# A change to a kernel

A Trainium2 kernel in raw Bass. Each change is traced through the code before it is run; then its result is given, and at the end why.

## The inputs

From the reference program:

~~~python
D_MODEL = 1024
BATCH = 1
SEQ = 128
DEPTH = 2
DEC_BATCH = 1
DEC_SEQ = 256
PAST_LEN = 128
GRID_W = 64
N_A_LAYERS = (DEPTH + 1) // 2
N_C_LAYERS = DEPTH // 2
MIX_W = D_MODEL
A_W = MIX_W // 2
HD_A = 64
H_A = A_W // HD_A
W_LORA = 64
A_LORA = 64
G_LORA = 128
A_COLS = 3 * A_W + 2 * W_LORA + 2 * A_LORA + G_LORA
B_W = MIX_W - A_W
H_B = 4
GD_B = B_W // H_B
CHUNK = 128
AB_COLS = A_COLS + 2 * B_W
CONV_W = 31
CONV_HALF = CONV_W // 2
N_KEYS = 128
N_EXPERTS = N_KEYS * N_KEYS
PEER_HEADS = 8
PEER_TOPK = 16
D_QUERY = 256
D_HALF = D_QUERY // 2
PEER_BLOCK = 128
EPS = 1e-6
LN_EPS = 1e-5
GN_EPS = 64e-5
kernel_name = 'hybrid_rwkv7_gmlp_conformer_peer_dit_step'
~~~

The reference program's inputs, by name, type and shape:

~~~text
x_prompt: float32 [1, 128, 1024]
x_sample: float32 [1, 256, 1024]
state_rwkv: float32 [1, 1, 2, 8, 64, 64]
c: float32 [1, 1024]
c_ctx: float32 [1024]
w_mod: float32 [2, 1024, 6144]
b_mod: float32 [2, 6144]
norm1: float32 [2, 1024]
norm2: float32 [2, 1024]
norm_f: float32 [1024]
w_in_ab: float32 [1, 1024, 2944]
mu_a: float32 [1, 1920]
w0: float32 [1, 2, 512]
w2: float32 [1, 2, 64, 512]
a0: float32 [1, 2, 512]
a2: float32 [1, 2, 64, 512]
g2: float32 [1, 128, 512]
k_k: float32 [1, 512]
k_a: float32 [1, 512]
r_k: float32 [1, 512]
lnx_g: float32 [1, 512]
lnx_b: float32 [1, 512]
lnv_g: float32 [1, 512]
lnv_b: float32 [1, 512]
w_s: float32 [1, 4, 128, 128]
b_s: float32 [1, 4, 128]
w_out_ab: float32 [1, 1024, 1024]
w_pw1: float32 [1, 1024, 2048]
b_pw1: float32 [1, 2048]
conv_k: float32 [1, 31, 1024]
conv_b: float32 [1, 1024]
lnc_g: float32 [1, 1024]
lnc_b: float32 [1, 1024]
w_pw2: float32 [1, 1024, 1024]
b_pw2: float32 [1, 1024]
w_query: float32 [2, 1024, 2048]
sub_keys: float32 [2, 2, 128, 128]
expert_u: float32 [2, 16384, 1024]
expert_v: float32 [2, 16384, 1024]
~~~

## The kernel

This version passes the check below. Parts that the changes do not touch are left out, as marked.

~~~python
from contextlib import ExitStack
import numpy as np
import concourse.bass as bass
from concourse import mybir
P = 128
D = 1024
DC = D // P
T_CTX, T_LAT = 128, 256
T = T_CTX + T_LAT
GROUPS = ((0, T_CTX), (T_CTX, T))
A_W = 512
HEAD = 64
NP_ = A_W // P
A_CH = 15
IN_CH = 23
CHUNK = 64
NCH = T // CHUNK
TS = T + 1
LAT0 = T_CTX + 1
CONV_W, HALO = 31, 15
# ... lines 21 to 29 stand in the diff
IN_SPLIT = 3
QT = 4
JQ = NK // QT
GRP = T // JQ
# ... lines 34 to 48 left out
SMALL = [
    ("ident", 128), ("mean_d", 128), ("iota", 128), ("zeros", 128), ("b_mod", 96), ("norm1", 16), ("norm2", 16),
    ("norm_f", 8), ("b_pw1", 16), ("conv_k", 8 * CONV_W), ("conv_b", 8), ("lnc_g", 8), ("lnc_b", 8), ("b_pw2", 8),
    ("sk", 2 * 2 * P), ("cvec", 16), ("sel", 4),
]
MIXER = [
    ("mean_p", 128), ("head_sum", 128), ("head_mean", 128), ("strict", 128), ("incl", 128), ("bands", 12 * 64),
    ("eye64", 64), ("keep", 2 * TS), ("pick", 128), ("mu", 15), ("w0", 8), ("a0", 8), ("k_k", 4), ("k_a", 4),
# ... lines 57 to 60 left out
def offsets(entries):
    at, out = 0, {}
    for name, n in entries:
        out[name] = (at, n)
        at += n
# ... lines 66 to 72 stand in the diff
    POS[_part] = _at
# ... lines 74 to 80 stand in the diff
START = [("q", j) for j in range(16)] + [("u", j) for j in range(JQ)]
N_START = len(START)
ROUTED = N_START - 3
PHASES = (
# ... lines 85 to 94 left out
        self.eng, self.sem, self.n = eng, sem, 0
# ... lines 96 to 136 left out
for _k, _d, _s in ((6, 0, 0), (7, 0, 2), (9, 1, 0)):
    for _q in range(4):
        MOD_STEP[RW_AT[(_d, "US"[_q % 2], _s + _q // 2)]] = (_k, _q)
for _k, _d, _s in ((6, 0, 2), (9, 1, 2)):
# ... lines 141 to 147 left out
def build_trunk(nc, x_t, small_d, mixer_d, w_tiles, e_u, e_v, y_t, s_new):
    ctx = ExitStack()
    with ctx:
        def sb(name, cols, dt=F32):
            return ctx.enter_context(nc.sbuf_tensor(name, [P, cols], dt))
        def sem(name):
            return ctx.enter_context(nc.semaphore(name))
        x_sb = sb("x_sb", DC * T)
        x3 = x_sb[:, :].rearrange("p (c t) -> p c t", t=T)
        ring = sb("ring", RING * D)
        small = sb("small", NSMALL)
        modv = sb("modv", 192)
        scale = sb("scale", 2 * 2 * 16)
        epsb = sb("epsb", 4)
        iota_h = sb("iota_h", P, F16)
        IN_AT = 20032
        MROW = D
        ARENA = 44096 - NMIXER - DC * T - 4
        with ExitStack() as mixers:
            h_sb = mixers.enter_context(nc.sbuf_tensor("h_sb", [P, DC * T + 4], F32))
            smallm = mixers.enter_context(nc.sbuf_tensor("smallm", [P, NMIXER], F32))
            arena = mixers.enter_context(nc.sbuf_tensor("arena", [P, ARENA], F32))
        with ExitStack() as parts:
            parts.enter_context(nc.sbuf_tensor("before_parts", [P, DC * T + 4 + NMIXER + IN_AT], F32))
            in_split = parts.enter_context(nc.sbuf_tensor("in_split", [P, IN_SPLIT * 2 * D], F32R))
            in_h = parts.enter_context(nc.sbuf_tensor("in_h", [P, 2 * DC * T], F32R))
        assert IN_AT + IN_SPLIT * 2 * D + 2 * DC * T <= ARENA - MROW
        in_hp = in_h[:, :].rearrange("p (x c t) -> p x c t", x=2, t=T)
        h3 = h_sb[:, 0:DC * T].rearrange("p (c t) -> p c t", t=T)
        split = sb("split", SPLIT * 2 * D, F32R)
# ... lines 178 to 190 left out
        bank = [halves[i // 4][:, i % 4 * 512:i % 4 * 512 + 512] for i in range(8)]
# ... lines 192 to 194 left out
        def sm(name, a=0, b=None):
            buf, at = (small, SM) if name in SM else (smallm, MX)
            o, n = at[name]
            return buf[:, o + a:o + (n if b is None else b)]
        def ar(o, n):
            assert o + n <= ARENA, (o, n)
            return arena[:, o:o + n]
# ... lines 202 to 207 stand in the diff
        tile_used = sem("split_tile_used")
        hi_ready = sem("tile_rounded")
        lo_ready = sem("tile_rest_ready")
        s_mixer = sem("mixer_consts_landed")
        row_ready = sem("mod_rows_evacuated")
# ... lines 213 to 230 left out
        mod_ready = sem("mod_scale_ready")
# ... lines 232 to 258 left out
        st_mm = sem("stat_products")
# ... lines 260 to 268 left out
        conv_act = sem("conv_activated")
        gm_norm = sem("gmlp_normed")
        out_used = sem("expert_out_added")
        res_done = sem("residual_added")
        ln_ready = sem("conv_inverse_root_ready")
        ln_spread = sem("conv_inverse_root_spread")
# ... lines 275 to 282 stand in the diff
        q_evac = sem("q_evacuated")
        s_mm = sem("scores_product")
        s_evac = sem("scores_evacuated")
        s_free = sem("scores_used")
# ... lines 287 to 298 left out
        sq3 = ar(0, 3072).rearrange("p (c t) -> p c t", t=T)
        root = ar(3072, T)
        rstd = ar(3072 + T, T)
        o = 0
        zs = ar(o, A_CH * TS).rearrange("p (c t) -> p c t", t=TS); o += A_CH * TS
        ZP = o
        zp = ar(o, A_CH * (TS + 2)).rearrange("p (c t) -> p c t", t=TS + 2)
        GM = ZP + A_CH * (TS + 2)
        gu = ar(GM, 4 * T).rearrange("p (c t) -> p c t", t=T)
        gv = ar(GM + 1536, 4 * T).rearrange("p (c t) -> p c t", t=T)
        gc = ar(GM + 3072, 4 * T).rearrange("p (c t) -> p c t", t=T)
        gs = ar(GM + 4608, 4 * T).rearrange("p (c t) -> p c t", t=T)
        gtok = ar(GM + 6144, 12 * P)
        yb = h_sb[:, 1540:1540 + 4 * T].rearrange("p (c t) -> p c t", t=T)
        kdsum = h_sb[:, 0:1540].rearrange("p (c t) -> p c t", t=TS)
        zshift = ar(GM + 7680, 2 * TS).rearrange("p (c t) -> p c t", t=TS)
        o = ZP
        def take(n):
            nonlocal o
            r = ar(o, n)
            o += n
            return r
        def c4(a):
            return a.rearrange("p (c t) -> p c t", t=TS)
# ... lines 323 to 327 left out
        xs_, us_ = ar(lt_o + 1536, 512), ar(lt_o + 1536 + 512, 512)
        tmp1, tmp2, tmp3 = (c4(ar(lt_o + i * 1540, 1540)) for i in range(3))
# ... lines 330 to 339 left out
        ya3 = ar(ZP + 1540, 4 * T)
        zc = ar(0, DC * NROW * ROWP).rearrange("p (c r t) -> p c r t", c=DC, t=ROWP)
        CO = DC * NROW * ROWP
        acc = ar(CO, DC * T).rearrange("p (c t) -> p c t", t=T)
        acq = ar(CO + 3072, DC * T).rearrange("p (c t) -> p c t", t=T)
        accs = ar(CO + 6144, DC * T).rearrange("p (c t) -> p c t", t=T)
        lroot = ar(CO + 9216 + T, T)
# ... lines 347 to 353 stand in the diff
        oh_i = hot_i[:, :].rearrange("p (s t i) -> p s t i", s=2, i=P)
        oh_j = hot_j[:, :].rearrange("p (t j) -> p t j", j=JQ)
        oh_g = hot_g[:, :].rearrange("p (t y j) -> p t y j", t=GRP, y=2)
        routeT = routes_t[:, :].rearrange("p (k t u) -> p k t u", t=T, u=2)
# ... lines 358 to 366 left out
        def take(n):
# ... lines 368 to 370 left out
            assert o <= 2 * QW
# ... lines 372 to 389 left out
        ge = take(T).rearrange("p (b h k) -> p b h k", b=3, k=16)
        gsum = take(24).rearrange("p (b h k) -> p b h k", b=3, k=1)
        routes = take(3 * T).rearrange("p (k b x) -> p k b x", k=3, b=3)
        mrow = arena[:, ARENA - MROW:ARENA]
# ... lines 394 to 401 stand in the diff
            return bank[4 + g if g < 3 else 3]
        def norm_bufs(which):
            return ((sq3, h3, root, rstd), (psq, ph, proot, prstd), (fsq, ph, proot, prstd))[which]
        def row(a, m):
            return a[:, m, :].rearrange("p (r t) -> p r t", t=ROW)
        block = ctx.enter_context(nc.Block())
        @block.sync
        def _(sp):
            def put(n, src, free, count):
                if free is not None:
                    sp.wait_ge(free, count)
                sl = n % RING
                sp.dma_start(ring[:, sl * D:(sl + 1) * D], src).then_inc(w_land[sl], 16)
            def load(n, src):
                m = n - RING
                if m < 0:
                    put(n, src, None, 0)
                elif m < N_DENSE0:
                    put(n, src, dense_used, dense(m))
                elif m < POS["pw1"]:
                    put(n, src, lo_ready, m - N_DENSE0 + 1)
                elif m < POS["peer1"]:
                    put(n, src, dense_used, dense(m))
                else:
                    put(n, src, lo_ready, SEQ_TILES + m - POS["peer1"] + 1)
            def experts(l, wq):
                base = POS["peer%d" % l]
                E0 = SEQ_TILES * l
                for k, (kind, j) in enumerate(START):
                    load(base + k, w_tiles[wq + j] if kind == "q" else e_u[l, j])
                for first, uq, vq, _ in PHASES:
                    kinds = [(e_u, uq)] * (uq is not None) + [(e_v, vq)] * (vq is not None)
                    steps = 4 // len(kinds)
                    with sp.Fori(0, JQ // steps) as it:
                        for k in range(4):
                            src, q = kinds[k % len(kinds)]
                            j = val(it, steps, q * JQ + k // len(kinds))
                            put(base + first + k, src[l, bass.ds(j, 1), :, :].rearrange("o i d -> (o i) d"),
                                lo_ready, val(it, 4, E0 + first + k - RING + 1))
            sp.dma_start(small[:, :], small_d).then_inc(s_small, 16)
# ... lines 442 to 450 stand in the diff
                    sp.dma_start(smallm[:, half:], mixer_d[:, half:]).then_inc(s_mixer, 16)
            sp.wait_ge(rw_evV, RW_EV[RW_AT[(1, "S", 1)]][1])
            for d in range(2):
                sp.dma_start(s_new[d].rearrange("q p i -> p q i"), sm("s0", d * 256, (d + 1) * 256)
                             .rearrange("p (q i) -> p q i", i=HEAD)).then_inc(s_out, 16)
            experts(0, T_Q0)
            for n in range(POS["pw1"], POS["peer1"]):
                load(n, w_tiles[n - POS["pw1"] + T_PW1])
            experts(1, T_Q1)
            for c in range(0, DC, 2):
                sp.wait_ge(y_ready, c + 2)
                sp.dma_start(y_t.rearrange("(c p) t -> p c t", p=P)[:, c:c + 2], ph[:, c:c + 2]).then_inc(s_out, 16)
            sp.wait_ge(s_out, 16 * (2 + DC // 2))
        @block.gpsimd
        def _(pool):
            pool.memset(zp[:, :, 0:1], 0.0).then_inc(pool_init, 1)
            pool.memset(zp[:, :, T_CTX + 1:T_CTX + 2], 0.0).then_inc(pool_init, 1)
            pool.memset(zp[:, :, TS + 1:TS + 2], 0.0).then_inc(pool_init, 1)
            pool.memset(epsb[:, 0:1], EPS * (32.0 / D) ** 2).then_inc(pool_init, 1)
            pool.memset(epsb[:, 1:2], LN_EPS / 16).then_inc(pool_init, 1)
            pool.memset(epsb[:, 2:3], GN_EPS).then_inc(pool_init, 1)
            pool.memset(epsb[:, 3:4], LN_EPS * (32.0 / D) ** 2).then_inc(pool_init, 1)
            def rests(l):
                n0, e0 = POS["peer%d" % l], SEQ_TILES * l
                def rest(k, i=0):
                    r, p_ = (n0 + k) % RING, (e0 + k) % SPLIT
                    pool.wait_ge(hi_ready, val(i, 4, e0 + k + 1))
                    pool.tensor_tensor(split[:, (2 * p_ + 1) * D:(2 * p_ + 2) * D], ring[:, r * D:(r + 1) * D],
                                       split[:, 2 * p_ * D:(2 * p_ + 1) * D].bitcast(F32), ALU.subtract)\
# ... lines 480 to 487 left out
                with pool.Fori(0, POOL_TILES // 4 - 1) as it:
                    for k in range(4, 8):
                        rest(k, it)
            for m in range(IN_CH):
# ... lines 492 to 496 left out
                r, o = (POS["in"] + m) % RING * D, m % IN_SPLIT * 2 * D
                pool.wait_ge(in_hi, m + 1)
                pool.tensor_tensor(in_split[:, o + D:o + 2 * D], ring[:, r:r + D], in_split[:, o:o + D].bitcast(F32),
                                   ALU.subtract).then_inc(in_lo, 1)
# ... lines 501 to 525 stand in the diff
            def round_tile(l, e, it=None):
                n = POS["peer%d" % l] + e
                r, p_ = n % RING, (SEQ_TILES * l + e) % SPLIT
                i = 0 if it is None else it
                act.wait_ge(w_land[r], val(i, 16, 16 * (n // RING + 1)))
                act.wait_ge(tile_used, val(i, 4, SEQ_TILES * l + e + 1))
                act.activation(split[:, 2 * p_ * D:(2 * p_ + 1) * D], ring[:, r * D:(r + 1) * D], ACT.Copy)\
                   .then_inc(hi_ready, 1)
            def in_round(m):
                n = POS["in"] + m
                act.wait_ge(w_land[n % RING], 16 * (n // RING + 1))
                o = m % IN_SPLIT * 2 * D
                act.activation(in_split[:, o:o + D], ring[:, n % RING * D:(n % RING + 1) * D], ACT.Copy)\
                   .then_inc(in_hi, 1)
            def norm_act(l, which, ready=None, count=None):
                u = norm_n[0]
                norm_n[0] += 1
                sq3, h3, root = norm_bufs(which)[:3]
# ... lines 544 to 547 left out
                act.wait_ge(ss_ready, u + 1)
                act.activation(root[:, 0:TQ], bank[0][:, 0:TQ], ACT.Sqrt, bias=epsb[:, 0:1], scale=(32.0 / D) ** 2)\
                   .then_inc(rt_ready, 1)
                if (l, which) == (0, 0):
# ... lines 552 to 561 stand in the diff
                        for e in range(EARLY):
                            round_tile(l, e)
                    for c in range(DC):
                        act.wait_ge(xn_ready, DC * u + c + 1)
                        a, b = GROUPS[1]
                        act.activation(h3[:, c, a:b], sq3[:, c, a:b], ACT.Identity,
                                       scale=scale5[:, l, which, c, 1:2],
                                       bias=mod4[:, l, 24 * which + c, 1:2]).then_inc(h_ready, 1)
                        if (l, which) == (0, 0):
                            act.wait_ge(h_ready, c + 1)
                            act.activation(in_hp[:, 0, c], h3[:, c], ACT.Copy).then_inc(in_h_hi, 1)
                        if which == 1:
                            act.wait_ge(h_ready, DC * (2 * l + 1) + c + 1)
                            act.activation(hp4[:, 0, c], ph[:, c], ACT.Copy).then_inc(hi_h, 1)
# ... lines 576 to 581 left out
            for m in range(IN_CH):
                act.wait_ge(dense_used, dense(POS["in"] + m))
                if m + IN_SPLIT < IN_CH:
                    in_round(m + IN_SPLIT)
                ps = bank[m % 4]
                if m < A_CH:
                    st.mark(act.activation(zp[:, m, 1:1 + T_CTX], ps[:, 0:T_CTX], ACT.Copy))
                    act.activation(zp[:, m, 1 + LAT0:1 + TS], ps[:, T_CTX:T], ACT.Copy).then_inc(z_evac, 1)
                else:
                    dst = gu[:, m - 15, :] if m < 19 else gv[:, m - 19, :]
                    act.activation(dst, ps[:, 0:T], ACT.Copy).then_inc(z_evac, 1)
# ... lines 593 to 595 left out
            act.wait_ge(st_mm, 8)
            act.activation(gs[:, 0, :], bank[4][:, 0:T], ACT.Sqrt, bias=epsb[:, 1:2], scale=1.0 / 16).then_inc(st_rt, 1)
            for g in range(4):
                act.wait_ge(gm_t, g + 1)
                act.activation(gtok[:, g * T:(g + 1) * T], bank[g][:, 0:T], ACT.Copy).then_inc(gm_te, 1)
            mod_evac(2)
            act.wait_ge(zs_ready, A_CH)
# ... lines 603 to 607 left out
            mod_evac(3)
            act.wait_ge(kk_ss, 4)
            act.activation(tmp1[:, 0, :], bank[4][:, 0:TS], ACT.Sqrt).then_inc(kk_rt, 1)
            for d in range(2):
# ... lines 612 to 625 left out
                act.activation(rt_, tmp3, ACT.Exp, scale=-DECAY).then_inc(ex_ready, 1)
                act.activation(kt_, tmp3, ACT.Exp, scale=DECAY).then_inc(ex_ready, 1)
                act.wait_ge(lw_sum, 2 * d + 2)
                act.activation(at_, tmp1, ACT.Exp, scale=-DECAY).then_inc(ex_ready, 1)
                mod_evac((5, 8)[d])
                for j, (dd, name, g, e) in enumerate(RW_JOBS):
# ... lines 632 to 651 left out
                    if name in ("X", "U"):
                        w = 256 * len(SCAN[d][g])
                        act.activation(dst[:, 0:w], ps[:, 0:w], ACT.Copy).then_inc(rw_evA, 1)
                    else:
                        act.activation(dst, ps[:, :], ACT.Copy).then_inc(rw_evA, 1)
# ... lines 657 to 660 left out
            for p in range(4):
                act.wait_ge(st_mm, 12 + p + 1)
                act.activation(gmean[:, p, :], bank[4 + p][:, 0:TS], ACT.Sqrt, bias=epsb[:, 2:3]).then_inc(st_rt, 1)
            norm_act(0, 1, res_done, lambda c: c + 1)
            def peer_act(l):
# ... lines 666 to 668 left out
                for e, (kind, j) in enumerate(START):
                    act.wait_ge(tile_used, E0 + e + 1 + SPLIT)
                    if kind == "q":
                        if j >= 2:
                            act.wait_ge(s_mm, 16 * l + j - 1)
                        act.activation(q_sb[:, j % 2, :], bank[j % 2][:, 0:T], ACT.Copy).then_inc(q_evac, 1)
# ... lines 675 to 688 left out
                for first, uq, vq, gq_ in PHASES:
# ... lines 690 to 692 left out
                    def coef_hi(i, s):
                        v = val(i, steps, V0 + vq * JQ + s)
                        sl = s % 2
                        act.activation(cp4[:, sl, 0, :],
                                       buf4[:, vq % 2, bass.ds(val(i, steps, s), 1), :].rearrange("p o t -> p (o t)"),
                                       ACT.Copy).then_inc(chi, 1)
                    def body(i, last):
                        for s in range(steps):
                            e = first + w * s
                            if uq is not None:
# ... lines 703 to 705 left out
                                round_tile(l, e + SPLIT, it=i)
                                ub = 6 if vq is not None else (6, 5)[s % 2]
                                act.activation(buf4[:, uq % 2, bass.ds(val(i, steps, s), 1), :]
# ... lines 709 to 711 left out
                            if vq is not None:
                                if not (last and s == steps - 1):
                                    coef_hi(i, s + 1)
                                if not (last and vq == QT - 1):
                                    act.wait_ge(tile_used, val(i, 4, E0 + e + 1 + SPLIT))
                                    round_tile(l, e + SPLIT, it=i)
# ... lines 718 to 723 left out
                    with act.Fori(0, n - 1) as it:
                        body(it, False)
                    body(n - 1, True)
                for b in range(3):
                    for hf in range(2):
                        act.activation(otok[:, b, hf * 512:(hf + 1) * 512], bank[2 * b + hf][:, :], ACT.Copy)\
                           .then_inc(out_evac, 1)
            def scores(l, j):
# ... lines 732 to 734 left out
                act.activation(sc_sb[:, j % 2, :, :], bank[2 + j % 2][:, 0:T].rearrange("p (b k) -> p b k", k=P),
                               ACT.Copy).then_inc(s_evac, 1)
            peer_act(0)
            norm_act(1, 0, out_used, lambda c: 2 * c + 2)
            for m in range(8):
                act.wait_ge(dense_used, dense(POS["pw1"] + 2 * m + 1))
                act.activation(glug[:, m % 2, :], bank[2 * (m % 2) + 1][:, 0:T], ACT.Sigmoid,
                               bias=sm("b_pw1", 8 + m, 9 + m)).then_inc(glu_g, 1)
                act.wait_ge(glu_done, m + 1)
                act.activation(zc[:, m, 0, HALO + ROW:ROWP], zc[:, m, 1, HALO:2 * HALO], ACT.Copy)\
# ... lines 745 to 760 stand in the diff
                act.activation(acq[:, c, :], accs[:, c, :], ACT.Square).then_inc(act_ready, 1)
# ... lines 762 to 772 stand in the diff
                    act.wait_ge(res_done, DC + m - 1)
                act.activation(pw2t[:, m % 2, :], bank[m % 4][:, 0:T], ACT.Identity,
                               bias=sm("b_pw2", m, m + 1)).then_inc(pw2_ev, 1)
            norm_act(1, 1, res_done, lambda c: DC + c + 1)
            peer_act(1)
            norm_act(0, 2, out_used, lambda c: 16 + 2 * c + 2)
        @block.tensor
        def _(pe):
            norm_n = [0]
            def landed(n):
                pe.wait_ge(w_land[n % RING], 16 * (n // RING + 1))
            def wt(n, c):
                o = (n % RING) * D + c * P
                return ring[:, o:o + P]
            def norm_pe(which=0):
                sq3 = norm_bufs(which)[0]
                u = norm_n[0]
                norm_n[0] += 1
                for c in range(DC):
                    pe.wait_ge(sq_ready, DC * u + c + 1)
                    for g in range(4):
                        mm = pe.matmul(bank[0][32 * g:32 * g + 32, 0:TQ], sm("mean_d", 0, 32),
                                       sq3[:, c, TQ * g:TQ * g + TQ], start=(c == 0), stop=(c == DC - 1),
                                       skip_group_check=True)
                mm.then_inc(ss_ready, 1)
            def norm_spread(which=0):
                rstd = norm_bufs(which)[3]
# ... lines 800 to 805 left out
            def linear(n, out, rhs, ready=None, before=0):
                landed(n)
                for c in range(DC):
                    if ready is not None:
                        pe.wait_ge(ready, before + c + 1)
                    mm = pe.matmul(out, wt(n, c), rhs[c], start=(c == 0), stop=(c == DC - 1))
                mm.then_inc(dense_used, 1)
            hs = [h3[:, c, :] for c in range(DC)]
            pe.sem_inc(tok_mm, 2)
            pe.sem_inc(tile_used, SPLIT)
            pe.wait_ge(silc_ready, 1)
            def mod_step(k, q):
# ... lines 818 to 825 stand in the diff
                    landed(POS["mod%d" % k] + c)
                for c in (2 * q, 2 * q + 1):
                    n = POS["mod%d" % k] + c
                    for hf in range(2):
                        o = (n % RING) * D + hf * 512
                        g = 32 * (hf + 2 * (c % 2))
                        mm = pe.matmul(mod_bank(k)[g:g + 2, :], sil3[:, c, :], ring[:, o:o + 512],
                                       start=False, stop=True, skip_group_check=True)
                    mm.then_inc(dense_used, 1)
# ... lines 835 to 840 stand in the diff
                    pe.wait_ge(mod_added, k)
                for c in range(8):
                    o = MOD_COL + 2 * c
                    r, hf = (k % 2) * 512 + c % 4 * P, c // 4
                    mm = pe.matmul(bank[7][:, o:o + 2], mrow[:, r:r + P], sm("sel", 2 * hf, 2 * hf + 2),
# ... lines 846 to 855 stand in the diff
                    pe.wait_ge(z_evac, m - 3)
                pe.wait_ge(in_lo, m + 1)
                for c in range(DC):
                    if m == 0:
                        pe.wait_ge(in_h_lo, c + 1)
                    for x, y in PARTS:
                        o = (m % IN_SPLIT * 2 + x) * D + c * P
                        mm = pe.matmul(bank[m % 4][:, 0:T], in_split[:, o:o + P], in_hp[:, y, c, :],
                                       start=(c == 0 and x == 0 and y == 0), stop=(c == DC - 1 and x == 1))
                mm.then_inc(dense_used, 1)
            pe.wait_ge(z_evac, IN_CH)
            pe.wait_ge(s_mixer, 32)
            for g in range(4):
                pe.matmul(bank[g][:, 0:T], sm("mean_p"), gv[:, g, :], start=True, stop=True).then_inc(st_mm, 1)
            for g in range(4):
                pe.wait_ge(act_ready, g + 1)
                pe.matmul(bank[4][32 * g:32 * g + 32, 0:T], sm("mean_p", 0, 32), gs[:, g, :], start=True, stop=True,
                          skip_group_check=True).then_inc(st_mm, 1)
            pe.wait_ge(st_in, 4)
            mod_step(2, 0)
# ... lines 876 to 879 left out
            for g in range(4):
                pe.wait_ge(gm_norm, g + 1)
                for b in range(3):
                    mm = pe.transpose(bank[g][:, b * P:(b + 1) * P], gc[:, g, b * P:(b + 1) * P], sm("ident"))
                mm.then_inc(gm_t, 1)
                if g < 3:
                    mod_step(2, g + 1)
            for g in range(4):
                pe.wait_ge(gm_te, g + 1)
                pe.matmul(half_bank(g)[:, 0:T].rearrange("p (b t) -> p b t", t=P), sm("keep", 1, 2)[0:1].to_broadcast([1, P]),
                          sm("b_s", g * P, (g + 1) * P)[0:1].unsqueeze(1).to_broadcast([1, 3, P]), start=True,
                          stop=False, skip_group_check=True)
                for b in range(3):
                    mm = pe.matmul(half_bank(g)[:, b * P:(b + 1) * P], gtok[:, g * T + b * P:g * T + (b + 1) * P],
                                   sm("w_sT", g * P, (g + 1) * P), start=False, stop=True, skip_group_check=True)
                mm.then_inc(gm_mm, 1)
                if g == 1:
                    mod_turn(2)
                if g == 2:
                    mod_step(3, 0)
            for q in range(1, 4):
                mod_step(3, q)
            pe.wait_ge(act_ready, 7)
            pe.wait_ge(gm_ev, 4)
            for p in range(4):
                pe.matmul(bank[4][32 * p:32 * p + 32, 0:TS], sm("head_sum", 48, 80), tmp2[:, p, :], start=True,
                          stop=True, skip_group_check=True).then_inc(kk_ss, 1)
            mod_turn(3)
# ... lines 908 to 913 left out
            for d in range(2):
# ... lines 915 to 943 left out
                for j, (dd, name, g, e) in enumerate(RW_JOBS):
# ... lines 945 to 959 left out
                    if name in ("X", "U", "S", "Y"):
                        s = g
                        for ci, (chain, c) in enumerate(SCAN[d][s]):
                            which = 0 if chain == "lat" else 1
# ... lines 964 to 1040 left out
            for p in range(4):
                pe.matmul(bank[p][:, 0:TS], sm("head_mean"), ysum[:, p, :], start=True, stop=True).then_inc(st_mm, 1)
            pe.wait_ge(act_ready, 8)
            for p in range(4):
                pe.matmul(bank[4 + p][:, 0:TS], sm("head_mean"), gq[:, p, :], start=True, stop=True)\
                  .then_inc(st_mm, 1)
            pe.wait_ge(sc_ready, 3)
            for p in range(4):
                pe.matmul(bank[p][:, 0:TS], sm("head_sum"), tmp0[:, p, :], start=True, stop=True).then_inc(kk_ss, 1)
# ... lines 1050 to 1059 left out
            for m in range(RING):
# ... lines 1061 to 1065 left out
                mm.then_inc(dense_used, 1)
# ... lines 1067 to 1072 left out
            def peer_pe(l):
# ... lines 1074 to 1116 left out
                for first, uq, vq, gq_ in PHASES:
# ... lines 1118 to 1147 left out
                    def values(e, sl):
                        for b in range(3):
                            for hf in range(2):
                                for x, y in PARTS:
                                    mm = pe.matmul(bank[2 * b + hf][:, :], cp4[:, sl, x, b * P:(b + 1) * P],
                                                   part(e, y, hf * 512, (hf + 1) * 512), start=False, stop=True,
                                                   skip_group_check=True)
                        mm.then_inc(tile_used, 1)
                    def body(i):
                        for s in range(steps):
# ... lines 1158 to 1172 left out
                            elif gq_ is not None:
# ... lines 1174 to 1176 left out
                    with pe.Fori(0, JQ // steps) as it:
                        body(it)
                pe.wait_ge(out_evac, 6 * l + 6)
                for c in range(DC):
                    if c >= 2:
                        pe.wait_ge(out_used, 16 * l + 2 * c - 2)
                    for b in range(3):
                        mm = pe.transpose(bank[6 + c % 2][:, b * P:(b + 1) * P], otok[:, b, c * P:(c + 1) * P],
                                          sm("ident"))
                    mm.then_inc(out_t, 1)
            peer_pe(0)
            norm_pe()
            norm_spread()
# ... lines 1190 to 1195 stand in the diff
                    if m >= 2:
# ... lines 1197 to 1209 stand in the diff
                    mm = pe.matmul(bank[5][32 * g:32 * g + 32, 0:TQ], sm("mean_d", 0, 32),
                                   acq[:, c, TQ * g:TQ * g + TQ], start=(c == 0), stop=(c == DC - 1),
                                   skip_group_check=True)
            mm.then_inc(st_mm, 1)
            pe.wait_ge(ln_ready, 1)
            for g in range(4):
# ... lines 1216 to 1229 stand in the diff
            peer_pe(1)
            norm_pe(2)
            norm_spread(2)
        @block.vector
        def _(dve):
# ... lines 1235 to 1239 left out
            def bc(ap, shape):
                return ap.to_broadcast(shape)
            def norm_inverse(which):
                root, rstd = norm_bufs(which)[2:]
# ... lines 1244 to 1246 left out
            def norm_dve(l, which):
                sq3, h3 = norm_bufs(which)[:2]
                final = which == 2
                if (l, which) != (0, 0):
                    norm_inverse(which)
# ... lines 1252 to 1257 left out
                dve.wait_ge(mod_ready, 2 * l + which + 1)
                a, b = GROUPS[0]
                first = st.n
                for c in range(DC + 1):
                    if c < DC:
                        st.mark(dve.tensor_tensor(quarters(sq3[:, c, :]), quarters(x3[:, c, :]), spread, ALU.mult))
                    if c >= 1:
                        dve.wait_ge(v_step, first + c)
                        dve.tensor_scalar(h3[:, c - 1, a:b], sq3[:, c - 1, a:b], scale5[:, l, which, c - 1, 0:1],
                                          mod4[:, l, 24 * which + c - 1, 0:1], ALU.mult, ALU.add)\
                           .then_inc(xn_ready, 1)
            def mod_add(k):
                dve.wait_ge(row_mm, k + 1)
                o = MOD_COL
                dve.tensor_tensor(modv[:, 16 * k:16 * k + 16].rearrange("p (c g) -> p c g", g=2),
                                  bank[7][:, o:o + 16].rearrange("p (c g) -> p c g", g=2),
                                  sm("b_mod", 8 * k, 8 * k + 8).unsqueeze(2).to_broadcast([P, 8, 2]), ALU.add)\
                   .then_inc(mod_added, 1)
                dve.wait_ge(mod_added, k + 1)
                l, n = k // 6, k % 6 // 3
                if k % 3 == 1:
                    dve.scalar_tensor_tensor(
                        scale5[:, l, n], mod4[:, l, 24 * n + 8:24 * n + 16], 1.0,
                        sm("norm%d" % (n + 1), 8 * l, 8 * l + 8).unsqueeze(2).to_broadcast([P, 8, 2]),
                        ALU.add, ALU.mult).then_inc(mod_ready, 1)
# ... lines 1283 to 1296 left out
            for g in range(4):
                dve.wait_ge(st_mm, g + 1)
# ... lines 1299 to 1301 left out
            for g in range(4):
                dve.wait_ge(gm_spread, g + 1)
                st.link(dve.tensor_tensor(gc[:, g, :], gc[:, g, :], spread_bank(g)[:, 0:T], ALU.mult))
                dve.tensor_scalar(gc[:, g, :], gc[:, g, :], sm("lnv_g", g, g + 1), sm("lnv_b", g, g + 1),
                                  ALU.mult, ALU.add).then_inc(gm_norm, 1)
# ... lines 1307 to 1311 left out
            dve.wait_ge(zs_ready, A_CH)
# ... lines 1313 to 1324 left out
            for d in range(2):
# ... lines 1326 to 1366 left out
                for j, (dd, name, g, e) in enumerate(RW_JOBS):
# ... lines 1368 to 1386 left out
                    elif name == "D0":
                        dve.wait_ge(lt_ready, 18 * d + g + 1)
                        st.mark(dve.tensor_tensor(grp(dm), ps3, eye, ALU.add))
                        dve.tensor_tensor(grp(dT), grp(em), eye, ALU.add).then_inc(rw_evV, 1)
                        dve.wait_ge(rw_evV, RW_EV[j][1])
                        dve.tensor_tensor(grp(em), grp(ltm), band(1), ALU.mult).then_inc(lt_ready, 1)
                    elif name[:2] == "GT":
                        lev = LEVELS.index(int(name[2:]))
                        dve.tensor_tensor(grp(dT), grp(dT), ps3, ALU.add).then_inc(rw_evV, 1)
                        if lev + 1 < len(LEVELS):
                            dve.tensor_tensor(grp(em), grp(ltm), band(lev + 2), ALU.mult).then_inc(lt_ready, 1)
                    elif name == "S":
                        s = g
                        n = len(SCAN[d][s])
                        for ci, (chain, c) in enumerate(SCAN[d][s]):
                            which = 0 if chain == "lat" else 1
# ... lines 1403 to 1436 left out
            for p in range(4):
                dve.wait_ge(st_mm, 8 + p + 1)
# ... lines 1439 to 1441 left out
            for p in range(4):
                dve.wait_ge(kk_ss, 4 + p + 1)
                dve.tensor_tensor(rt_[:, p, :], zs[:, 8 + p, :], bank[p][:, 0:TS], ALU.mult).then_inc(bonus_read, 1)
# ... lines 1445 to 1465 left out
            for m in range(8):
                dve.wait_ge(dense_used, dense(POS["out"] + m))
# ... lines 1468 to 1489 left out
            def peer_dve(l):
# ... lines 1491 to 1544 left out
                for first, uq, vq, gq_ in PHASES:
# ... lines 1546 to 1582 left out
                    def gate_half(i, s, h):
# ... lines 1584 to 1591 left out
                        dve.tensor_reduce(total, cols, AX, ALU.add).then_inc(sum_ready, 1)
# ... lines 1593 to 1595 left out
                    def body(i, last):
                        for s in range(steps):
# ... lines 1598 to 1611 left out
                            if gq_ is not None:
                                gb = 7 if (vq is not None) else (7, 4)[s % 2]
                                dve.wait_ge(tok_mm, val(i, steps, M0 + gq_ * JQ + s + 3))
                                dst = buf4[:, gq_ % 2, :, bass.ds(val(i, steps * GRP, s * GRP), GRP)]
# ... lines 1616 to 1630 left out
                    with dve.Fori(0, n - 1) as it:
                        body(it, False)
# ... lines 1633 to 1640 left out
            def conv(m, i, t):
                out = row((acc, accs)[t % 2], m)
                dve.wait_ge(conv_tap, val(i, TAP_ROUND, m * DVE_TAPS + t - 1))
                dve.scalar_tensor_tensor(out, zc[:, m, :, bass.ds(val(i, TAP_ROUND, t), ROW)],
# ... lines 1645 to 1654 stand in the diff
                    zc[:, m, :, HALO:HALO + ROW], bank[2 * (m % 2)][:, 0:T].rearrange("p (r t) -> p r t", t=ROW),
                    sm("b_pw1", m, m + 1), glug[:, m % 2, :].rearrange("p (r t) -> p r t", t=ROW),
                    ALU.add, ALU.mult).then_inc(glu_done, 1)
                if m >= 2:
                    conv_join(m - 2)
                dve.wait_ge(halo_done, 2 * m + 2)
                dve.tensor_scalar(row(acc, m), zc[:, m, :, 0:ROW], sm("conv_k", m, m + 1), sm("conv_b", m, m + 1),
                                  ALU.mult, ALU.add).then_inc(conv_tap, 1)
# ... lines 1663 to 1683 stand in the diff
                residual(1, 16, m, pw2t[:, m % 2, :], None).then_inc(res_done, 1)
            dve.wait_ge(res_done, 16)
            norm_dve(1, 1)
            peer_dve(1)
            dve.wait_ge(out_used, 32)
            norm_dve(0, 2)
def _constants():
    c = {}
    c["ident"] = np.eye(P)
    c["mean_d"] = np.full((P, P), 1.0 / D)
# ... lines 1694 to 1709 left out
    keep = np.ones((2, TS))
# ... lines 1711 to 1722 left out
def _tiles(w):
    n = w.shape[1] // P
    return w.reshape(DC, P, n, P).transpose(2, 1, 0, 3).reshape(n, P, D)
def kernel(**inputs):
# ... lines 1727 to 1729 left out
    sm = _constants()
# ... lines 1731 to 1739 left out
        sm[k] = _cols(a[k][0])
# ... lines 1741 to 1754 left out
    small, mixer = (np.ascontiguousarray(cc([sm[k] for k, _ in part], 1)) for part in (SMALL, MIXER))
    pw1 = _tiles(a["w_pw1"][0])
    pw1 = pw1.reshape(2, 8, P, D).transpose(1, 0, 2, 3).reshape(16, P, D)
    mod = [a["w_mod"][l].reshape(DC, P, 6, D).transpose(2, 0, 1, 3).reshape(48, P, D) for l in range(2)]
# ... lines 1759 to 1775 left out
~~~

## The check

Each version is built for the chip and then run in the instruction-level simulator with its race detector on. The run must end, and the outputs must be finite and agree with the reference within bounds. A version can fail by a data race, a semaphore race, a deadlock, NaN or inf, wrong values, a read of memory that it has not written, or a refusal by the build. The simulator fills memory that was never written with NaN and refuses most reads of bytes that still belong to an earlier tile.

## Change 1, to the kernel above

~~~diff
--- before.py
+++ after.py
@@ -21,9 +21,9 @@
 ROW = 64
 NROW = T // ROW
 ROWP = ROW + 2 * HALO
-DVE_TAPS = 19
-POOL_TAPS = CONV_W - DVE_TAPS
-TAP_STEP, TAP_ROUND = 4, 4
+DVE_TAPS = 24
+PE_TAPS = CONV_W - DVE_TAPS
+TAP_ROUND = 4
 NK = 128
 RING = 4
 SPLIT = 4
@@ -66,7 +66,8 @@
     return out, at
 SM, NSMALL = offsets(SMALL)
 MX, NMIXER = offsets(MIXER)
-STREAM = [("mod0", DC), ("mod1", DC), ("in", IN_CH)] + [("mod%d" % _k, DC) for _k in range(2, 10)] + [
+HEAD_T = 2 * DC
+STREAM = [("in", IN_CH)] + [("mod%d" % _k, DC) for _k in range(2, 10)] + [
     ("out", 8), ("peer0", SEQ_TILES), ("pw1", 16), ("mod10", DC), ("mod11", DC), ("pw2", 8), ("peer1", SEQ_TILES)]
 POS, _at = {}, 0
 for _part, _n in STREAM:
@@ -74,7 +75,7 @@
     _at += _n
 N_DENSE0 = POS["peer0"]
 N_DENSE = POS["peer1"] - SEQ_TILES
-T_Q0, T_PW1, T_Q1 = N_DENSE0, N_DENSE0 + 16, N_DENSE + 16
+T_Q0, T_PW1, T_Q1 = HEAD_T + N_DENSE0, HEAD_T + N_DENSE0 + 16, HEAD_T + N_DENSE + 16
 EARLY = 2
 def dense(n):
     return n + 1 - (SEQ_TILES if n >= POS["pw1"] else 0)
@@ -202,6 +203,8 @@
         mod4 = modv[:, :].rearrange("p (l c g) -> p l c g", l=2, g=2)
         scale5 = scale[:, :].rearrange("p (l n c g) -> p l n c g", l=2, n=2, g=2)
         s_x = sem("x_landed")
+        head_land = [sem("head_tiles_landed%d" % i) for i in range(HEAD_T // 2)]
+        head_rows = sem("head_mod_rows")
         s_small = sem("small_landed")
         w_land = [sem("w_landed%d" % i) for i in range(RING)]
         dense_used = sem("dense_tile_used")
@@ -275,8 +278,8 @@
         glu_g = sem("glu_gate_ready")
         glu_done = sem("glu_done")
         conv_tap = sem("conv_taps_added")
-        prod_ready = sem("conv_products_ready")
-        pool_tap = sem("conv_products_added")
+        diag_ready = sem("conv_diagonals_ready")
+        tap_mm = sem("conv_tap_products")
         conv_done = sem("conv_chunks_done")
         halo_done = sem("halo_done")
         pw2_ev = sem("pw2_evacuated")
@@ -347,7 +350,7 @@
         lrstd = ar(CO + 9216 + 2 * T, T)
         glug = ar(CO + 9216 + 3 * T, 2 * T).rearrange("p (c t) -> p c t", t=T)
         pw2t = ar(CO + 9216 + 5 * T, 2 * T).rearrange("p (c t) -> p c t", t=T)
-        prod = ar(CO + 9216 + 7 * T, 2 * POOL_TAPS * T).rearrange("p (s w t) -> p s w t", s=2, t=T)
+        diag = ar(CO + 9216 + 7 * T, DC * PE_TAPS * P).rearrange("p (m w c) -> p m w c", m=DC, c=P)
         buf4 = gated[:, :].rearrange("p (w j t) -> p w j t", w=2, t=T)
         def pairs(ap):
             return ap.rearrange("p t (c u) -> p t c u", u=2)
@@ -394,8 +397,17 @@
         silc = sm("cvec")
         sil3 = silc.rearrange("p (c g) -> p c g", g=2)
         nil = sm("zeros").bitcast(BF16)
+        def head_tile(i):
+            if i < 4:
+                return smallm[:, i * D:(i + 1) * D]
+            if i < 7:
+                return h_sb[:, (i - 4) * D:(i - 3) * D]
+            if i == 7:
+                return ar(3072 + 2 * T, D)
+            return ar(ZP + A_CH * (TS + 2) + (i - 8) * D, D)
+        assert ZP + A_CH * (TS + 2) + DC * D <= IN_AT
         def mod_bank(k):
-            return bank[2 + k if k < 2 else 7 if k < 10 else 6]
+            return bank[2 + k if k < 2 else 7 if k < 10 else (5, 2)[k - 10]]
         def half_bank(p):
             return bank[4 + p if p < 3 else 0]
         def spread_bank(g):
@@ -442,9 +454,11 @@
             xd = x_t.rearrange("(c p) t -> p c t", p=P)
             for c in (0, 4):
                 sp.dma_start(x3[:, c:c + 4], xd[:, c:c + 4]).then_inc(s_x, 16)
+            for i in range(HEAD_T):
+                sp.dma_start(head_tile(i), w_tiles[i]).then_inc(head_land[i // 2], 16)
             half = NMIXER // 2
             for n in range(N_DENSE0):
-                load(n, w_tiles[n])
+                load(n, w_tiles[HEAD_T + n])
                 if n == POS["in"] + 4:
                     sp.dma_start(smallm[:, 0:half], mixer_d[:, 0:half]).then_inc(s_mixer, 16)
                 if n == POS["in"] + 6:
@@ -501,25 +515,16 @@
             rests(0)
             pool.wait_ge(h_ready, 24)
             pool.memset(zc[:, :, :, :], 0.0).then_inc(pool_init, 1)
-            for m in range(DC):
-                pool.wait_ge(prod_ready, POOL_TAPS * (m + 1))
-                pr = prod[:, m % 2]
-                q = POOL_TAPS // 4
-                pool.tensor_tensor(pr[:, 0:2 * q], pr[:, 0:2 * q], pr[:, 2 * q:4 * q], ALU.add).then_inc(pool_tap, 1)
-                pool.wait_ge(pool_tap, 4 * m + 1)
-                pool.tensor_tensor(pr[:, 0:q], pr[:, 0:q], pr[:, q:2 * q], ALU.add).then_inc(pool_tap, 1)
-                pool.wait_ge(pool_tap, 4 * m + 2)
-                pool.tensor_tensor(pr[:, 0], pr[:, 0], pr[:, 1], ALU.add).then_inc(pool_tap, 1)
-                pool.wait_ge(pool_tap, 4 * m + 3)
-                pool.tensor_tensor(acq[:, m, :], pr[:, 0], pr[:, 2], ALU.add).then_inc(pool_tap, 1)
             rests(1)
         @block.scalar
         def _(act):
             st = Steps(act, a_step)
             norm_n = [0]
             def mod_evac(k):
-                act.wait_ge(dense_used, dense(POS["mod%d" % k] + 7))
-                if k >= 2:
+                if k < 2:
+                    act.wait_ge(head_rows, k + 1)
+                else:
+                    act.wait_ge(dense_used, dense(POS["mod%d" % k] + 7))
                     act.wait_ge(row_mm, k - 1)
                 act.activation(mrow[:, (k % 2) * 512:(k % 2 + 1) * 512], mod_bank(k)[:, :], ACT.Copy)\
                    .then_inc(row_ready, 1)
@@ -552,10 +557,10 @@
                     mod_evac(0)
                     mod_evac(1)
                 if which < 2:
-                    act.wait_ge(mod_ready, 2 * l + which + 1)
                     if (l, which) == (0, 0):
                         for m in range(IN_SPLIT):
                             in_round(m)
+                    act.wait_ge(mod_ready, 2 * l + which + 1)
                     if which == 1 and l == 0:
                         act.wait_ge(s_out, 32)
                     if which == 1:
@@ -745,16 +750,10 @@
                    .then_inc(halo_done, 1)
                 act.activation(zc[:, m, 1, 0:HALO], zc[:, m, 0, ROW:HALO + ROW], ACT.Copy).then_inc(halo_done, 1)
                 act.wait_ge(halo_done, 2 * m + 2)
-                if m >= 2:
-                    act.wait_ge(pool_tap, 4 * m - 4)
-                with act.Fori(0, POOL_TAPS // TAP_STEP) as it:
-                    for t in range(TAP_STEP):
-                        w = DVE_TAPS + t
-                        act.activation(prod[:, m % 2, bass.ds(it * TAP_STEP + t, 1), :].rearrange(
-                                           "p o (r t) -> p (o r) t", t=ROW),
-                                       zc[:, m, :, bass.ds(it * TAP_STEP + w, ROW)], ACT.Copy,
-                                       scale=small[:, bass.ds(it * (DC * TAP_STEP) + (SM["conv_k"][0] + DC * w + m),
-                                                              1)]).then_inc(prod_ready, 1)
+                for w in range(PE_TAPS):
+                    k = DC * (DVE_TAPS + w) + m
+                    act.activation(diag[:, m, w, :], sm("ident"), ACT.Copy, scale=sm("conv_k", k, k + 1))\
+                       .then_inc(diag_ready, 1)
             mod_evac(10)
             for c in range(DC):
                 act.wait_ge(st_in, 6 + c)
@@ -762,11 +761,11 @@
             act.wait_ge(st_mm, 18)
             act.activation(lroot[:, 0:TQ], bank[5][:, 0:TQ], ACT.Sqrt, bias=epsb[:, 3:4], scale=(32.0 / D) ** 2)\
                .then_inc(st_rt, 1)
+            mod_evac(11)
             for c in range(DC):
                 act.wait_ge(st_in, 14 + c)
                 act.activation(h3[:, c, :], accs[:, c, :], ACT.Silu, scale=sm("lnc_g", c, c + 1),
                                bias=sm("lnc_b", c, c + 1)).then_inc(conv_act, 1)
-            mod_evac(11)
             for m in range(8):
                 act.wait_ge(dense_used, dense(POS["pw2"] + m))
                 if m >= 2:
@@ -818,8 +817,8 @@
                 if q == 0:
                     if 2 <= k < 10:
                         pe.wait_ge(mod_added, k)
-                    elif k >= 10:
-                        pe.wait_ge(row_ready, k)
+                    elif k == 11:
+                        pe.wait_ge(glu_done, 8)
                     pe.matmul(mod_bank(k)[:, :], nil[:, 0:P], nil.unsqueeze(1).to_broadcast([P, 2, 2 * P]),
                               start=True, stop=True)
                 for c in (2 * q, 2 * q + 1):
@@ -835,6 +834,18 @@
             def mod_rows(k):
                 for q in range(4):
                     mod_step(k, q)
+            def head_mod_rows(k):
+                pe.matmul(mod_bank(k)[:, :], nil[:, 0:P], nil.unsqueeze(1).to_broadcast([P, 2, 2 * P]),
+                          start=True, stop=True)
+                for c in range(DC):
+                    if c % 2 == 0:
+                        pe.wait_ge(head_land[(DC * k + c) // 2], 16)
+                    for hf in range(2):
+                        g = 32 * (hf + 2 * (c % 2))
+                        mm = pe.matmul(mod_bank(k)[g:g + 2, :], sil3[:, c, :],
+                                       head_tile(DC * k + c)[:, hf * 512:(hf + 1) * 512],
+                                       start=False, stop=True, skip_group_check=True)
+                mm.then_inc(head_rows, 1)
             def mod_turn(k):
                 pe.wait_ge(row_ready, k + 1)
                 if k >= 1:
@@ -846,10 +857,10 @@
                                    start=True, stop=True)
                 mm.then_inc(row_mm, 1)
             norm_pe()
-            mod_rows(0)
-            mod_rows(1)
+            head_mod_rows(0)
             norm_spread()
             mod_turn(0)
+            head_mod_rows(1)
             mod_turn(1)
             for m in range(IN_CH):
                 if m >= 4:
@@ -1190,6 +1201,16 @@
             def mean(c):
                 pe.wait_ge(conv_done, c + 1)
                 return pe.matmul(bank[4][:, 0:T], sm("mean_d"), acc[:, c, :], start=(c == 0), stop=(c == DC - 1))
+            def taps(m):
+                pe.wait_ge(halo_done, 2 * m + 2)
+                pe.wait_ge(diag_ready, PE_TAPS * (m + 1))
+                if m >= 2:
+                    pe.wait_ge(conv_done, m - 1)
+                for w in range(PE_TAPS):
+                    t = DVE_TAPS + w
+                    mm = pe.matmul(bank[6 + m % 2][:, 0:T].rearrange("p (r t) -> p r t", t=ROW), diag[:, m, w, :],
+                                   zc[:, m, :, t:t + ROW], start=(w == 0), stop=(w == PE_TAPS - 1))
+                mm.then_inc(tap_mm, 1)
             pe.wait_ge(out_used, 16)
             for m in range(8):
                 for w in range(2):
@@ -1197,13 +1218,24 @@
                         pe.wait_ge(glu_done, m - 1)
                     linear(POS["pw1"] + 2 * m + w, bank[2 * (m % 2) + w][:, 0:T], hs,
                            h_ready if m == w == 0 else None, 2 * DC)
+                if m == 7:
+                    mod_step(10, 0)
+                    mod_step(10, 1)
+                if m >= 1:
+                    taps(m - 1)
                 if m >= 3:
                     mean(m - 3)
-            pe.wait_ge(glu_done, 7)
-            mod_rows(10)
-            for c in range(DC - 3, DC):
-                mm = mean(c)
-            mm.then_inc(st_mm, 1)
+            mod_step(10, 2)
+            mod_step(10, 3)
+            taps(DC - 1)
+            mod_step(11, 0)
+            mod_step(11, 1)
+            mean(5)
+            mod_step(11, 2)
+            mean(6)
+            mod_step(11, 3)
+            mean(7).then_inc(st_mm, 1)
+            mod_turn(10)
             for c in range(DC):
                 pe.wait_ge(act_ready, 9 + c)
                 for g in range(4):
@@ -1216,14 +1248,11 @@
                 mm = pe.matmul(bank[g][:, 0:TQ], sm("mean_d")[32 * g:32 * g + 32],
                                lrstd[32 * g:32 * g + 32, 0:TQ], start=True, stop=True)
             mm.then_inc(ln_spread, 1)
-            mod_turn(10)
-            mod_rows(11)
-            pe.wait_ge(conv_act, 8)
             mod_turn(11)
             for m in range(8):
                 if m >= 4:
                     pe.wait_ge(pw2_ev, m - 3)
-                linear(POS["pw2"] + m, bank[m % 4][:, 0:T], hs)
+                linear(POS["pw2"] + m, bank[m % 4][:, 0:T], hs, conv_act if m == 0 else None)
             norm_pe(1)
             norm_spread(1)
             pe.wait_ge(res_done, 16)
@@ -1645,10 +1674,11 @@
                                          small[:, bass.ds(val(i, DC * TAP_ROUND, SM["conv_k"][0] + DC * t + m), 1)],
                                          out, ALU.mult, ALU.add).then_inc(conv_tap, 1)
             def conv_join(m):
-                dve.wait_ge(pool_tap, 4 * (m + 1))
+                dve.wait_ge(tap_mm, m + 1)
                 dve.wait_ge(conv_tap, DVE_TAPS * (m + 1))
                 st.link(dve.tensor_tensor(acc[:, m, :], acc[:, m, :], accs[:, m, :], ALU.add))
-                dve.tensor_tensor(acc[:, m, :], acc[:, m, :], acq[:, m, :], ALU.add).then_inc(conv_done, 1)
+                dve.tensor_tensor(acc[:, m, :], acc[:, m, :], bank[6 + m % 2][:, 0:T], ALU.add)\
+                   .then_inc(conv_done, 1)
             for m in range(DC):
                 dve.wait_ge(glu_g, m + 1)
                 dve.scalar_tensor_tensor(
@@ -1663,21 +1693,22 @@
                 dve.tensor_scalar(row(accs, m), zc[:, m, :, 1:1 + ROW], sm("conv_k", DC + m, DC + m + 1), None,
                                   ALU.mult).then_inc(conv_tap, 1)
                 conv(m, 0, 2)
-                with dve.Fori(0, (DVE_TAPS - 3) // TAP_ROUND) as it:
+                conv(m, 0, 3)
+                with dve.Fori(0, (DVE_TAPS - 4) // TAP_ROUND) as it:
                     for t in range(TAP_ROUND):
-                        conv(m, it, 3 + t)
+                        conv(m, it, 4 + t)
             conv_join(DC - 2)
             conv_join(DC - 1)
             dve.wait_ge(st_mm, 17)
             for c in range(DC):
                 dve.tensor_tensor(accs[:, c, :], acc[:, c, :], bank[4][:, 0:T], ALU.subtract).then_inc(st_in, 1)
+            mod_add(10)
             dve.wait_ge(st_in, 13)
             dve.wait_ge(st_rt, 6)
             dve.reciprocal(lrstd[:, 0:TQ], lroot[:, 0:TQ]).then_inc(ln_ready, 1)
             dve.wait_ge(ln_spread, 1)
             for c in range(DC):
                 dve.tensor_tensor(quarters(accs[:, c, :]), quarters(accs[:, c, :]), spread_ln, ALU.mult).then_inc(st_in, 1)
-            mod_add(10)
             mod_add(11)
             for m in range(8):
                 dve.wait_ge(pw2_ev, m + 1)
~~~

### Trace

1. Hunks in order.
   - Constants: `DVE_TAPS` goes from 19 to 24, and `PE_TAPS` is 7.
   - `STREAM` loses mod0 and mod1, so `POS["in"]` is 0. `T_Q0`, `T_PW1` and `T_Q1` gain `HEAD_T` = 16.
   - New semaphores are `head_land[0..7]`, `head_rows`, `diag_ready` and `tap_mm`; `prod_ready` and `pool_tap` go.
   - `prod` becomes `diag` (8·7·128 = 7168 columns).
   - `head_tile` lays 16 tiles over `smallm`, `h_sb` and the arena.
   - `mod_bank(10)` is bank 5 and `mod_bank(11)` is bank 2; both were bank 6.
   - Sync loads the head tiles on their own semaphores. Pool loses the product sums.
   - Scalar: `mod_evac` for k < 2 waits `head_rows`, `in_round` moves before the `mod_ready` wait, the products become diagonals, and `mod_evac(11)` moves before the Silu loop.
   - Tensor: `head_mod_rows` and `taps` on banks 6/7 are new, mod 10 and 11 are interleaved, `mod_turn(10)` is earlier, and pw2 waits `conv_act` per chunk.
   - Vector: the join reads PSUM, there are four peeled taps, and `mod_add(10)` is earlier.

2. Do the head tiles overlap anything live? Tiles 4..6 take `h_sb` 0..3071 of 3076. Tile 7 takes arena 3840..4863, past `rstd`, which ends at 3840. ZP is 15·385 = 5775, and tiles 8..15 start at 5775+5805 = 11580 and end at 19772, below `IN_AT` 20032. The Pool memsets of `zp` lie in 5775..11579. Tiles 0..3 need 4096 columns of `smallm`; some MIXER entries are left out, so that size cannot be formed here.

3. When are those bytes overwritten? The mixer load at n = 4 follows `load(4)`, which waits `dense_used` ≥ dense(0) = 1. That increment is on the first in-product, after both `head_mod_rows` in Tensor's order, and matmuls complete in program order. `h3` waits `mod_ready` ≥ 1, which comes after `row_mm` 2, `row_ready` 2 and `head_rows` 2. Both uses are ordered.

4. Are two DMAs sharing one `head_land` semaphore a hazard? `then_inc(head_land[i // 2], 16)` gives 32 for a pair, but Tensor waits `pe.wait_ge(head_land[(DC * k + c) // 2], 16)` at even c, then reads tiles c and c+1. The Trainium skill's DMA page says that with two DMAs in flight on one semaphore, a partial count can be met by a mix of their engine completions; only the full count means that all data landed. At c = 0 the value 16 can be tile 0 alone, and tile 1 is read in the c = 1 trip with no further wait. So this is a real fault: the DMA write of tile 1 is unordered with the matmul that reads it, and the wait for 16 can be met by different increments. The same holds for all eight pairs.

5. Could another wait cover tile 1? Before `head_mod_rows(0)` there are `silc_ready` and the `sq_ready` waits of `norm_pe`. These depend on `s_small` and `s_x`, issued earlier than the head tiles. Completion is not FIFO per issuing engine, and nothing there concerns later DMAs. `head_land[0]` at 16 is the only gate, so the read of tile 1 stays open.

6. Stream positions: everything moved by 16, a multiple of RING 4, so slots stay. `load(n, w_tiles[HEAD_T + n])` puts tile 16 at n = 0, the first in tile. Moving `in_round(0..2)` earlier needs only `w_land`, and `in_split` starts at 20032, clear of the head tiles. `mod_step` is no longer called for 0 or 1. These agree.

7. Bank 3 for mod 1 is now written after `norm_spread`, whose lines are left out; its banks are not decided here.

8. Vector taps: 0, 1, 2, 3 peeled, then (24−4)/4 = 5 rounds of 4..23, 24 increments per m. `conv_tap` waits m·24+t−1, which closes at t = 4, 12 and 23. The 7 Tensor taps use t = 24..30, and column t+64 reaches 94 = ROWP.

9. Taps and join. At Tensor m = 1, taps(0) waits `halo_done` 2 and `diag_ready` 7. At m = 4, taps(3) waits `conv_done` 2, join(1), done in Vector's m = 3 trip. At the end taps(7) waits `conv_done` 6, join(5), in Vector's m = 7 trip; join(7) needs `tap_mm` 8. There is no cycle. The join has one PSUM input, which is legal. `diag` ends at 4512+9216+2688+7168 = 23584, short of the old `prod` end at 25632.

10. Bank 7 holds both odd taps and `mod_turn`. `mod_turn(10)` follows mean(7), which waits `conv_done` 8, so join(7) has read bank 7. Bank 5: the statistics matmuls follow `mod_turn(10)`, which waits `row_ready` 11, so the evacuation of row 10 is over. Both banks are ordered.

11. Bank 2 with row 11: `mod_step(11, 0)` waits `glu_done` 8, so Vector's glu read is finished. Who reads row 11, and who overwrites it? Scalar does the `lroot` Sqrt (`st_rt` 6), then `mod_evac(11)` reads all of bank 2. Vector on `st_rt` 6 makes `lrstd` and raises `ln_ready`. Tensor waits only `ln_ready` 1, then writes `bank[g][:, 0:TQ]` for g = 0..3, bank 2 included, with start=True. The wait on `row_ready` 12 stands in `mod_turn(11)`, after the spread. So the spread and the evacuation both hang off the same Sqrt with nothing between them: a race on bank 2, and a bank collision by the PSUM page. The old bank 6 kept them apart.

12. pw2 start: `linear(..., conv_act if m == 0 else None)` writes bank 0 once `conv_act` ≥ 1. That implies only `st_in` 14, Vector's first spread multiply. Multiplies c = 1..7 still read `spread_ln`, which must be the spread in banks 0..3. `mod_turn(11)` waits `row_ready` and `mod_added` 11, and `mod_add(10)` ran before the multiplies, so neither covers them. The old wait for `conv_act` 8 did. This is a second PSUM race, with bank 0 overwritten early.

13. Removed waits: `pool_tap` and `prod_ready` have no remaining user in the printed lines. `mod_add(10)` needs `row_mm` 11 from `mod_turn(10)`, which needs only `mod_evac(10)` and `mod_added` 10; no deadlock arises.

14. Weighing: three unordered pairs remain. The paired head semaphore is met first, and it could be reported as a semaphore race or as a data race on the tile; a detector that tolerates two same-queue increments would still reach bank 2 and bank 0. Those two have no ordering edge on any schedule, and the bank 2 pair can overlap in time, since Scalar's 512-column read runs beside a 96-column reciprocal and short matmuls. The forecast is a data race, with the semaphore race as the alternative label.

Verdict before the run: it fails with a data race (chance of passing: 4 in 100).

### Result

The version failed with a semaphore race.

~~~text
SemaphoreRace: PE (I-3676) waits for semaphore $101 head_tiles_landed0 >= 16, which can be met by SP (I-55) (incremented it to 16) and also by SP (I-56) (incremented it to 32): on hardware the wait may pass after either.
~~~

## Trying a fix

Step 4 found this fault: I-55 and I-56 are the loads of tiles 0 and 1, both on `head_tiles_landed0`, and PE waits for 16 of their 32. The full 32 is needed for each pair. The open bank races of steps 11 and 12 need `row_ready` 12 and `st_in` 21.

~~~diff
--- before.py
+++ after.py
@@ -840,5 +840,5 @@
                 for c in range(DC):
                     if c % 2 == 0:
-                        pe.wait_ge(head_land[(DC * k + c) // 2], 16)
+                        pe.wait_ge(head_land[(DC * k + c) // 2], 32)
                     for hf in range(2):
                         g = 32 * (hf + 2 * (c % 2))
@@ -1245,4 +1245,5 @@
             mm.then_inc(st_mm, 1)
             pe.wait_ge(ln_ready, 1)
+            pe.wait_ge(row_ready, 12)
             for g in range(4):
                 mm = pe.matmul(bank[g][:, 0:TQ], sm("mean_d")[32 * g:32 * g + 32],
@@ -1250,4 +1251,5 @@
             mm.then_inc(ln_spread, 1)
             mod_turn(11)
+            pe.wait_ge(st_in, 21)
             for m in range(8):
                 if m >= 4:
~~~

Each pair's 32 is its semaphore's total, so both tiles have landed. `row_ready` 12 comes from `mod_evac(11)`, which needs only earlier Tensor work, and `st_in` 21 is 13 plus eight spread multiplies, which do not wait for pw2. Neither wait closes a cycle. The remaining risks are the left-out banks of `norm_spread`, the size of `smallm` and any fault the first message hid; a pass is more likely than not. Chance of passing: 80 in 100.

The patched version passed the check.

The run confirms that a full count of 32 removes the semaphore race, though the patched version was not run on a chip. No run tested the `row_ready` 12 and `st_in` 21 waits alone, so they are not proven. The patch cures the fault. The `st_in` 21 wait orders the first pw2 matmul, which writes bank 0, after the last spread multiply. That it is needed rests on `spread_ln` lying in banks 0 to 3, and its definition is among the lines left out. The `row_ready` wait could stand at g = 2, since only bank 2 needs it.

## Why change 1 failed

Among DMAs that share one semaphore, an increment that a wait did not count is safe only when it is ordered after the wait, or after the increments that the wait counted. The second load of a pair is ordered after neither; the Trainium skill's DMA page adds that DMAs in flight finish engine by engine, so a partial count may mix both. On a chip, by that page, the mod rows could be built from stale bytes. The old code loaded these tiles through the ring, with `landed` waiting `16 * (n // RING + 1)` on each slot's own semaphore and slot reuse gated by the tile's use.

The trace in hindsight. Steps 4 and 5 found the cause, but step 14 and the verdict chose the wrong kind of failure. Step 14 says the paired semaphore "is met first", then sets two later PSUM pairs above it because they have "no ordering edge on any schedule". The ambiguous wait is just as certain: one wait and two increments unordered with each other are printed, independent of any timing, and `head_mod_rows(0)` runs long before the `lroot` spread. Step 4 had already written "the wait for 16 can be met by different increments", which is what a semaphore race is. Step 14 also supposed, unchecked, that a detector might tolerate two increments from one queue.

Steps 11 and 12 describe later pairs that the failing run did not report. The patched version orders both, and no run had them open with the head wait mended, so no run shows what the check would have said of them.

To carry over. When a change puts several DMAs on one semaphore, list for each wait the increments that it does not count. Each of them must be ordered after the wait, or after the increments that the wait counted. One that is ordered after neither is a semaphore race in itself, whatever the timing.
